# A change to a kernel

A Trainium2 kernel in raw Bass. Each change is traced through the code before it is run; then its result is given, and at the end why.

## The inputs

From the reference program:

~~~python
D_MODEL = 1024
BATCH = 1
SEQ = 256
DEPTH = 1
CHUNK = 64
ROPE_THETA = 10000.0
NORM_EPS = 1e-6
MLA_HEADS = 8
MLA_Q_LORA = 384
MLA_KV_LORA = 256
MLA_NOPE = 128
MLA_ROPE = 64
MLA_V = 128
MLA_QK = MLA_NOPE + MLA_ROPE
MLA_Q_BLOCK = 128
DSA_HEADS = 8
DSA_HEAD_DIM = 128
IDX_HEADS = 8
IDX_HEAD_DIM = 64
IDX_ROPE = 32
DSA_TOPK_MAX = 256
DSA_Q_BLOCK = 16
N_BRANCHES = 2
IN_SPLIT_SIZES = (
    MLA_Q_LORA,
    MLA_KV_LORA,
    MLA_ROPE,
    3 * DSA_HEADS * DSA_HEAD_DIM,
    IDX_HEADS * IDX_HEAD_DIM,
    IDX_HEAD_DIM,
    IDX_HEADS,
    N_BRANCHES * D_MODEL,
)
D_IN = (MLA_Q_LORA + MLA_KV_LORA + MLA_ROPE + 3 * DSA_HEADS * DSA_HEAD_DIM
        + IDX_HEADS * IDX_HEAD_DIM + IDX_HEAD_DIM + IDX_HEADS + N_BRANCHES * D_MODEL)
N_EXPERTS = 32
MOE_TOP_K = 4
D_EXPERT = 1024
SWIGLU_LIMIT = 7.0
SWIGLU_ALPHA = 1.702
MOE_BLOCK = 128
kernel_name = "hybrid_mla_dsa_gated_moe_block"
_drawn_inputs = setup_inputs
def setup_inputs(seed: int = 0) -> dict:
    key = jax.random.key(seed)
    ks = jax.random.split(key, 20)
    def w(k, shape, fan_in):
        return jax.random.normal(k, shape, jnp.float32) * (fan_in ** -0.5)
    def gain(k, shape):
        return 1.0 + 0.05 * jax.random.normal(k, shape, jnp.float32)
    def bias(k, shape, scale=0.01):
        return scale * jax.random.normal(k, shape, jnp.float32)
    L = DEPTH
    return {
        "x": jax.random.normal(ks[0], (BATCH, SEQ, D_MODEL), jnp.float32),
        "norm_attn_g": gain(ks[1], (L, D_MODEL)),
        "w_in": w(ks[2], (L, D_MODEL, D_IN), D_MODEL),
        "q_lora_g": gain(ks[3], (L, MLA_Q_LORA)),
        "kv_lora_g": gain(ks[4], (L, MLA_KV_LORA)),
        "w_uq": w(ks[5], (L, MLA_Q_LORA, MLA_HEADS * MLA_QK), MLA_Q_LORA),
        "w_uk": w(ks[6], (L, MLA_KV_LORA, MLA_HEADS * MLA_NOPE), MLA_KV_LORA),
        "w_uv": w(ks[7], (L, MLA_KV_LORA, MLA_HEADS * MLA_V), MLA_KV_LORA),
        "w_o_mla": w(ks[8], (L, MLA_HEADS * MLA_V, D_MODEL), MLA_HEADS * MLA_V),
        "w_o_dsa": w(ks[9], (L, DSA_HEADS * DSA_HEAD_DIM, D_MODEL), DSA_HEADS * DSA_HEAD_DIM),
        "b_gate": bias(ks[10], (L, N_BRANCHES * D_MODEL), 0.1),
        "w_out": w(ks[11], (L, D_MODEL, D_MODEL), D_MODEL),
        "norm_ffn_g": gain(ks[12], (L, D_MODEL)),
        "w_router": w(ks[13], (L, D_MODEL, N_EXPERTS), D_MODEL),
        "b_router": bias(ks[14], (L, N_EXPERTS)),
        "w_gate_up": w(ks[15], (L, N_EXPERTS, D_MODEL, 2 * D_EXPERT), D_MODEL),
        "b_gate_up": bias(ks[16], (L, N_EXPERTS, 2 * D_EXPERT)),
        "w_down": w(ks[17], (L, N_EXPERTS, D_EXPERT, D_MODEL), D_EXPERT),
        "b_down": bias(ks[18], (L, N_EXPERTS, D_MODEL)),
        "norm_final_g": gain(ks[19], (D_MODEL,)),
    }
def setup_inputs(seed=0):
    import zlib
    import numpy as np
    out = dict(_drawn_inputs(seed))
    spreads = {}
    factors = {'q_lora_g': 2.893, 'b_gate_up': 8.0, 'b_down': 8.0}
    for name, (base, spread) in spreads.items():
        noise = np.random.default_rng([zlib.crc32(name.encode()), seed]).standard_normal(out[name].shape)
        drawn = base * np.exp(spread * noise) if base else spread * noise
        out[name] = __import__('jax').numpy.asarray(drawn.astype(out[name].dtype))
    for name, factor in factors.items():
        out[name] = (out[name] * factor).astype(out[name].dtype)
    return out
~~~

## The kernel

This version passes the check below. Parts that the changes do not touch are left out, as marked.

~~~python
import concourse.bass as bass
from concourse import mybir
from contextlib import ExitStack
D_MODEL = 1024
SEQ = 256
CHUNK = 64
NORM_EPS = 1e-6
ROPE_THETA = 10000.0
HEADS = 8
HD = 128
Q_LORA = 384
KV_LORA = 256
MLA_ROPE = 64
MLA_QK = HD + MLA_ROPE
IDX_HEADS = 8
IDX_DIM = 64
IDX_ROPE = 32
TOP_K = SEQ // 4
N_EXPERTS = 32
MOE_TOP_K = 4
D_EXPERT = 1024
SWIGLU_LIMIT = 7.0
SWIGLU_ALPHA = 1.702
P = 128
T = SEQ // P
KD = D_MODEL // P
COLS = 512
W_LAT = Q_LORA + KV_LORA + MLA_ROPE
W_IDX = IDX_HEADS * IDX_DIM + IDX_DIM + IDX_HEADS
C_QKV = W_LAT
C_IDX = C_QKV + 3 * HEADS * HD
C_GATE = C_IDX + W_IDX
D_IN = C_GATE + 2 * D_MODEL
LATC = W_LAT // 2
IDXC = W_IDX // 2
SLOTS = 64
ASSIGNED = SEQ * MOE_TOP_K
MAX_EXTRA = (ASSIGNED - 1) // SLOTS
EXTRA_COLS = 16
assert MAX_EXTRA < EXTRA_COLS
MASKED = -(2.0 ** 100)
TAKEN = -(2.0 ** 127)
RING = 6
RINGW = 4096
CONST = {}
_at = 0
for _name, _w in (("ident", P), ("cos_d", T * HD), ("sin_d", T * HD), ("cos_m", T * MLA_ROPE),
                  ("sin_m", T * MLA_ROPE), ("cos_i", T * IDX_ROPE), ("sin_i", T * IDX_ROPE),
                  ("chunk_mask", 3 * P), ("before", P), ("ones", P), ("slot_no", SLOTS),
                  ("extra_base", EXTRA_COLS), ("extra_no", EXTRA_COLS), ("row_of", 4 * SLOTS)):
    CONST[_name] = (_at, _w)
    _at += _w
CONST_W = _at
def hybrid_block_kernel(nc, x, norm_attn_g, w_in, q_lora_g, kv_lora_g, w_uq, w_uk, w_uv, w_o_mla, w_o_dsa,
# ... lines 55 to 58 left out
    ALU = mybir.AluOpType
    ACT = mybir.ActivationFunctionType
    AX = mybir.AxisListType.X
# ... lines 62 to 72 left out
    dn_v = w_down.rearrange("a e (h p k) n -> (a e) h p k n", h=2, k=4)
    bgu_v = b_gate_up.rearrange("a e (n c) -> (a e) n c", c=COLS)
    bdn_v = b_down.rearrange("a e n -> (a e) n")
    READER = {"lat0": "lat01", "lat1": "lat11", "idx0": "idx01", "idx1": "idx11", "uqn": "qn3", "uqr": "qr1",
              "ukv": "vm11"}
    READER.update({f"qkv{c}": (f"qk{c}1" if c < 4 else f"v{c - 4}1") for c in range(6)})
    READER.update({f"gate{c}": f"gate{c}1" for c in range(4)})
    READER.update({f"{u}{c}": f"{n}{c}1" for u, n in (("oa", "ya"), ("ob", "yb"), ("wo", "xo")) for c in range(2)})
    UNITS = list(READER)
    DMAS = {"uqn": 3, "uqr": 3, "ukv": 2}
    NU = len(UNITS)
    loaded = [0] * RING
    UNIT = {}
    for n, name in enumerate(UNITS):
        s = n % RING
        loaded[s] += 16 * DMAS.get(name, 1)
        UNIT[name] = (s, loaded[s], UNITS[n - RING] if n >= RING else None)
    LOADS, PLACES, PERIOD = 6, 9, 3
    GU_LOADS = 4
    freed = [(NU + j) % RING for j in range(RING)]
    SPARE_A, SPARE_B, SPARE_C = RING, RING + 1, RING + 2
    ORDER = [SPARE_A, SPARE_B] + freed + [SPARE_C]
    LAST_FRONT = {s: READER[UNITS[NU - RING + j]] for j, s in enumerate(freed)}
# ... lines 96 to 103 left out
    QK = [(c, t) for c in range(4) for t in range(T)]
# ... lines 105 to 109 left out
    NH = 2 * HEADS
    BETWEEN = {1 + 2 * n: ("v", n // T, n % T) for n in range(2 * T)}
# ... lines 112 to 117 left out
    for t in range(T):
        tiles += [f"mT{t}{q}" for q in range(2)] + [f"xo{c}{t}" for c in range(2)]
        if t == T - 1:
            tiles[-1:-1] = ["nT00", "nT01"]
    tiles += ["logits", "nT10", "nT11", "rank", "count", "gT"]
    NBANK = 8
    ROUTING = {"logits": 7, "nT10": 4, "nT11": 5, "rank": 5, "count": 4, "gT": 6}
    TILE, USES = {}, [0] * NBANK
# ... lines 126 to 129 left out
    with ExitStack() as ctx:
        def sb(name, cols, parts=P, dt=fp32):
            return ctx.enter_context(nc.sbuf_tensor(name, [parts, cols], dt))
        def sem(name):
            return ctx.enter_context(nc.semaphore(name))
# ... lines 135 to 144 left out
        mem_lt = sb("mem_lt", 1280)
        roped = sb("roped", 3 * COLS)
        rot_a = sb("rot_a", COLS)
        rot_b = sb("rot_b", COLS)
        att = sb("att", 7 * 3 * P)
        kr_pad = sb("kr_pad", T * 3 * MLA_ROPE)
        ki_pad = sb("ki_pad", T * 3 * IDX_DIM)
# ... lines 152 to 157 left out
        N_ATT, N_LAT, N_FFN, N_OUT = 0, T, 3 * T, 4 * T
# ... lines 159 to 161 left out
        table_i = sb("table_i", 2 * EXTRA_COLS, 1, i32)
        def const(name, t=None):
            a, w = CONST[name]
            if t is None:
                return cst[:, a:a + w]
            w //= T
            return cst[:, a + t * w:a + (t + 1) * w]
        ident = const("ident")
        X = resid[:, :].rearrange("p (t d) -> p t d", t=T)
        HT = hT_m[:, :].rearrange("p (k n) -> p k n", k=KD)
        H = mem_q[:, :].rearrange("p (t d) -> p t d", t=T)
        QI = mem_q[:, 0:1024].rearrange("p (g n) -> p g n", g=4)
        QT = mem_q[:, :].rearrange("p (h n) -> p h n", h=HEADS)
        IDX = mem_k[:, 0:T * W_IDX].rearrange("p (t d) -> p t d", t=T)
        KI = mem_k[:, 1280:1280 + 2 * SEQ].rearrange("p (e n) -> p e n", e=2)
        KT = mem_k[:, :].rearrange("p (h n) -> p h n", h=HEADS)
        gain_ffn = mem_k[:, 0:D_MODEL]
        gain_out = mem_lt[:, 0:D_MODEL]
        LAT = mem_v[:, 0:T * W_LAT].rearrange("p (t d) -> p t d", t=T)
        VD = mem_v[:, :].rearrange("p (t d) -> p t d", t=T)
        MG = VD
        HN = VD
        QN = mem_qn[:, :].rearrange("p (h n) -> p h n", h=HEADS)
        lora_gain = mem_qr[:, 0:Q_LORA + KV_LORA]
        QR = mem_qr[:, :].rearrange("p (g n) -> p g n", g=4)
        gain_attn = mem_kv[:, 0:D_MODEL]
        KN = mem_kv[:, 0:2048].rearrange("p (h n) -> p h n", h=HEADS)
        VM = mem_kv[:, 2048:4096].rearrange("p (t d) -> p t d", t=T)
        G = mem_kv[:, :].rearrange("p (t d) -> p t d", t=T)
        gate_bias = [mem_qr[:, 0:COLS], mem_qr[:, COLS:2 * COLS], mem_lt[:, 0:COLS], mem_lt[:, COLS:2 * COLS]]
        LT = mem_lt[:, :].rearrange("p (k n) -> p k n", k=5)
        KR = krT[:, :].rearrange("p (e n) -> p e n", e=2)
        S = [att[:, 3 * P * b:3 * P * (b + 1)] for b in range(2)]
        PR = [att[:, 3 * P * (2 + b):3 * P * (3 + b)] for b in range(3)]
        PT = [att[:, 3 * P * (5 + b):3 * P * (6 + b)] for b in range(2)]
        RELU = [att[:, COLS * b:COLS * (b + 1)] for b in range(2)]
        q_rot = [att[:, COLS * (2 + t):COLS * (3 + t)] for t in range(T)]
        w_rt = att[:, 0:KD * N_EXPERTS].rearrange("p (k n) -> p k n", k=KD)
        b_rt = att[:, KD * N_EXPERTS:(KD + 1) * N_EXPERTS]
        XG = att[:, 512:1024]
        XGT = att[:, 1024:1536].rearrange("p (k s) -> p k s", k=4)
        GC = att[:, 1536:2048]
        AC = att[:, 2048:2560]
        junk = att[:, 1536:2560]
        SG = roped[:, 0:512]
        Y_0 = roped[:, 0:512]
        ACT_T = roped[:, 512:1024].rearrange("p (k s) -> p k s", k=4)
        BIAS = roped[:, 1024:1536]
        Y = rot_b[:, :]
        PGT = mem_qr[:, 0:512].rearrange("p (h n) -> p h n", h=2)
        GP = mem_qr[:, 512:640].rearrange("p (t s) -> p t s", t=T)
        PG = mem_qr[:, 640:1024].rearrange("p (t s) -> p t s", t=T)
        place = [(r[:, 0:RINGW // 2], r[:, RINGW // 2:RINGW]) for r in ring]
        place += [(mem_kv[:, 0:2048], mem_kv[:, 2048:4096]), (mem_q[:, :], mem_qn[:, :]), (hT_m[:, :], mem_k[:, :])]
        whole = [r[:, :] for r in ring] + [mem_kv[:, :], None, None]
        def by_te(ap):
            return ap.rearrange("p (t e) -> p t e", t=T)
        TE = T * N_EXPERTS
        LGE, CH, GT_, R1, DX, IX, U2, VG = [krT[:, n * TE:(n + 1) * TE] for n in range(8)]
        _r = [0]
        def small(cols):
            _r[0] += cols
            return score[:, _r[0] - cols:_r[0]]
        LPAD, LREP = [small(T * (N_EXPERTS + MOE_TOP_K)) for _ in range(2)]
        REP = small(T * 8)
        nmx, gs, grs, W1, GW = [small(T) for _ in range(5)]
        NB, EXTRA_END, EXTRA_AT = [small(N_EXPERTS) for _ in range(3)]
        assert _r[0] <= 3 * P
        ET = GC
        ER = sel_mask[:, 0:EXTRA_COLS + 1]
        LGE3, CH3, GT3, R13, DX3, LPAD3, LREP3, REP3 = [by_te(a) for a in (LGE, CH, GT_, R1, DX, LPAD, LREP, REP)]
        LG3 = LPAD3[:, :, 0:N_EXPERTS]
        kr_pad3 = kr_pad[:, :].rearrange("p (t d) -> p t d", t=T)
        ki_pad3 = ki_pad[:, :].rearrange("p (t d) -> p t d", t=T)
        bank = [ctx.enter_context(nc.psum_tensor(f"bank{b}", [P, COLS], fp32)) for b in range(NBANK)]
        BG, BL, BY, BM = bank[4], bank[5], bank[6], bank[7]
        def ps(name):
            return bank[TILE[name][0]]
        unit_loaded = [sem(f"unit_loaded{s}") for s in range(RING)]
        load_used = [sem(f"load_used{j}") for j in range(LOADS)]
        psum_full = [sem(f"psum_full{b}") for b in range(NBANK)]
        psum_emptied = [sem(f"psum_emptied{b}") for b in range(NBANK)]
        const_in = sem("const_in")
        ident_in = sem("ident_in")
        x_in = [sem(f"x_in{t}") for t in range(T)]
        gain_in = sem("gain_in")
        lora_in = sem("lora_in")
        gate_bias_in = sem("gate_bias_in")
        router_in = sem("router_in")
        out_gain_in = sem("out_gain_in")
        b_down_in = sem("b_down_in")
        bias_in = sem("bias_in")
        squares = sem("squares")
        means = sem("means")
        roots = sem("roots")
        rstd_ready = sem("rstd_ready")
        h_ready = sem("h_ready")
        lat_ready = sem("lat_ready")
        idx_roped = sem("idx_roped")
        kr_roped = sem("kr_roped")
        tok_roped = sem("tok_roped")
        relu_used = sem("relu_used")
        masked = sem("masked")
        exped = sem("exped")
        normed = sem("normed")
        gate_sig = sem("gate_sig")
        merged = sem("merged")
        resid_done = sem("resid_done")
        hf_ready = sem("hf_ready")
        hn_ready = sem("hn_ready")
        logits_in = sem("logits_in")
        router_exp = sem("router_exp")
        chosen = sem("chosen")
        table = sem("table")
        gates_in = sem("gates_in")
        pads_zero = sem("pads_zero")
        zeroed = sem("zeroed")
        dve_step = sem("dve_step")
        p_ready = sem("p_ready")
        pg_ready = sem("pg_ready")
        xg_ps = sem("xg_ps")
        xg_sb = sem("xg_sb")
        xgT_ps = sem("xgT_ps")
        xgT_sb = sem("xgT_sb")
        bias_used = sem("bias_used")
        h_done = sem("h_done")
        clipped = sem("clipped")
# ... lines 289 to 303 left out
        def wait_full(eng, name):
            b, n = TILE[name]
            eng.wait_ge(psum_full[b], n + 1)
        def wait_sb(eng, name):
            b, n = TILE[name]
            eng.wait_ge(psum_emptied[b], n + 1)
        def emptied(name):
            return psum_emptied[TILE[name][0]]
        def full(name):
            return psum_full[TILE[name][0]]
        def loads_landed(m, r, j):
            n = LOADS * r + j
            s = ORDER[n % PLACES]
            each = 16 if whole[s] is not None else 32
            before = loaded[s] if s < RING else 0
            return s, before + each * (n // PLACES + 1) + each * 2 * m
        def over_extra(eng, prepare, item, n_extra):
            with eng.If(n_extra > 0):
                prepare()
                with eng.Fori(0, MAX_EXTRA) as q:
                    with eng.If(q < n_extra):
                        item(q)
        def over_extra_by_period(eng, prepare, item, n_extra):
            m0, r0 = divmod(N_EXPERTS, PERIOD)
            with eng.If(n_extra > 0):
                prepare()
                with eng.Fori(0, MAX_EXTRA // PERIOD) as g:
                    for k in range(PERIOD):
                        dm, r = divmod(r0 + k, PERIOD)
                        with eng.If(g * PERIOD + k < n_extra):
                            item(g + (m0 + dm), r, g * PERIOD + k)
        def load_n_extra(eng):
            eng.wait_ge(table, 1)
            return eng.value_load(table_i[0:1, EXTRA_COLS:EXTRA_COLS + 1], min_val=0, max_val=MAX_EXTRA)
        def row(v):
            return v.rearrange("a n -> (a n)").partition_broadcast(P)
        def tok(t):
            return slice(t * P, (t + 1) * P)
        @block.sync
        def _(sp):
            def load(name, parts):
                slot, _, before = UNIT[name]
                if before:
                    wait_full(sp, READER[before])
                for dst, src in parts(ring[slot]):
                    sp.dma_start(dst, src).then_inc(unit_loaded[slot], 16)
            def cols(view, a, n, k):
                return lambda r: [(r[:, 0:k * n].rearrange("p (k n) -> p k n", k=k), view[:, :, a:a + n])]
            for t in range(T):
                sp.dma_start(X[:, t, :], x_v[:, t, :]).then_inc(x_in[t], 16)
            for c in range(2):
                load(f"lat{c}", cols(w_in_v, c * LATC, LATC, KD))
            for c in range(2):
                load(f"idx{c}", cols(w_in_v, C_IDX + c * IDXC, IDXC, KD))
            load("uqn", lambda r: [(r[:, k * 1024:(k + 1) * 1024].rearrange("p (h c) -> p h c", c=HD),
                                    uq_v[:, k, :, 0:HD]) for k in range(3)])
            load("uqr", lambda r: [(r[:, k * 512:(k + 1) * 512].rearrange("p (h c) -> p h c", c=MLA_ROPE),
                                    uq_v[:, k, :, HD:MLA_QK]) for k in range(3)])
            load("ukv", lambda r: [(r[:, v * 2048:(v + 1) * 2048].rearrange("p (k n) -> p k n", k=2), w)
                                   for v, w in enumerate((uk_v, uv_v))])
            for c in range(6):
                load(f"qkv{c}", cols(w_in_v, C_QKV + c * COLS, COLS, KD))
            for c in range(4):
                load(f"gate{c}", cols(w_in_v, C_GATE + c * COLS, COLS, KD))
            for n, v in (("oa", oa_v), ("ob", ob_v), ("wo", wo_v)):
                for c in range(2):
                    load(f"{n}{c}", cols(v, c * COLS, COLS, KD))
            def item_load(r, j, e):
                s = ORDER[(LOADS * r + j) % PLACES]
                if j < GU_LOADS:
                    src, k = gu_v[e, j // 2, :, 2 * (j % 2):2 * (j % 2) + 2, :], 2
                else:
                    src, k = dn_v[e, j - GU_LOADS, :, :, :], 4
                src = src.rearrange("e p k n -> p (e k) n")
                if whole[s] is not None:
                    sp.dma_start(whole[s].rearrange("p (k n) -> p k n", k=k), src).then_inc(place_loaded[s], 16)
                else:
                    for h in range(2):
                        sp.dma_start(place[s][h].rearrange("p (k n) -> p k n", k=k // 2),
                                     src[:, h * k // 2:(h + 1) * k // 2, :]).then_inc(place_loaded[s], 16)
            def bias_load(e):
                sp.dma_start(BIAS[0:4, :], bgu_v[e, :, :].rearrange("e n c -> (e n) c")).then_inc(bias_in, 16)
            for n in range(PLACES):
                if ORDER[n] < RING:
                    wait_full(sp, LAST_FRONT[ORDER[n]])
                elif ORDER[n] == SPARE_C:
                    wait_full(sp, "logits")
                    sp.wait_ge(hf_ready, 2 * T)
                else:
                    wait_sb(sp, f"yb1{T - 1}")
                if n == LOADS:
                    sp.wait_ge(zeroed, 3)
                    bias_load(slice(0, 1))
                i, j = divmod(n, LOADS)
                item_load(i, j, slice(i, i + 1))
            def item(i, r, e, first=0):
                for j in range(first, LOADS):
                    if j == 0:
                        sp.wait_ge(h_done, i - 1)
                    elif j == 1:
                        sp.wait_ge(load_used[4], i - 1)
                    elif j == 2:
                        sp.wait_ge(y_ps, i - 1)
                    else:
                        sp.wait_ge(load_used[j - 3], i)
                    if j == 3:
                        sp.wait_ge(bias_used, i)
                        bias_load(e)
                    item_load(r, j, e)
            item(1, 1, slice(1, 2), 3)
            item(2, 2, slice(2, 3))
            with sp.Fori(1, N_EXPERTS // PERIOD) as m:
                for r in range(PERIOD):
                    item(m * PERIOD + r, r, bass.ds(m * PERIOD + r, 1))
            for i in range(N_EXPERTS - N_EXPERTS % PERIOD, N_EXPERTS):
                item(i, i % PERIOD, slice(i, i + 1))
            def extra(m, r, q):
                e = sp.value_load(table_i[0:1, bass.ds(q, 1)], min_val=0, max_val=N_EXPERTS - 1)
                item(q + N_EXPERTS, r, bass.ds(e, 1))
            over_extra_by_period(sp, lambda: None, extra, load_n_extra(sp))
            for t in range(T):
                sp.wait_ge(out_ready, t + 1)
                sp.dma_start(out_v[:, t, :], X[:, t, :]).then_inc(stored, 16)
            sp.wait_ge(stored, 16 * T)
        @block.gpsimd
        def _(pool):
            nc.gpsimd.memset(kr_pad[:, :], 0.0).then_inc(pads_zero, 1)
            nc.gpsimd.memset(ki_pad[:, :], 0.0).then_inc(pads_zero, 1)
            wait_sb(pool, f"yb1{T - 1}")
            nc.gpsimd.memset(BIAS[:, :], 0.0).then_inc(zeroed, 1)
            nc.gpsimd.memset(PG[:, :, :], 0.0).then_inc(zeroed, 1)
            nc.gpsimd.memset(Y_0, 0.0).then_inc(zeroed, 1)
            pool.wait_ge(zeroed, 3)
            for h in range(2):
                pool.dma_start(Y_0[SLOTS * h:SLOTS * h + N_EXPERTS, :], bdn_v[:, h * COLS:(h + 1) * COLS])\
                    .then_inc(b_down_in, 16)
            pool.wait_ge(b_down_in, 32)
        @block.scalar
        def _(act):
            act.dma_start(gain_attn, row(norm_attn_g)).then_inc(gain_in, 16)
            act.dma_start(cst[:, 0:P], consts[:, 0:P]).then_inc(ident_in, 16)
            act.dma_start(cst[:, P:CONST_W], consts[:, P:CONST_W]).then_inc(const_in, 16)
            act.dma_start(lora_gain[:, 0:Q_LORA], row(q_lora_g)).then_inc(lora_in, 16)
            act.dma_start(lora_gain[:, Q_LORA:Q_LORA + KV_LORA], row(kv_lora_g)).then_inc(lora_in, 16)
            n_squares = [0]
            def square(dst, src, junk):
                if n_squares[0]:
                    act.wait_ge(squares, n_squares[0])
                nc.scalar.activation(junk, src, ACT.Square, accum_out=dst).then_inc(squares, 1)
                n_squares[0] += 1
            def roots_of(n, a, b):
                act.wait_ge(means, n)
                nc.scalar.activation(root[:, a:b], msq[:, a:b], ACT.Sqrt).then_inc(roots, 1)
            def evacuate(name, dst, src, scale=None):
                wait_full(act, name)
                if scale is None:
                    ins = nc.scalar.activation(dst, src, ACT.Copy)
                else:
                    ins = nc.scalar.activation(dst, src, ACT.Identity, scale=scale)
                ins.then_inc(emptied(name), 1)
            def blocks(name, k=4):
                return ps(name)[:, 0:k * P].rearrange("p (k n) -> p k n", k=k)
            for t in range(T):
                act.wait_ge(x_in[t], 16)
                square(ssq[:, N_ATT + t:N_ATT + t + 1], X[:, t, :], VM[:, 0, :])
            for t in range(T):
                for q in range(2):
# ... lines 471 to 473 left out
            def att_scale(t):
                return rstd[:, N_ATT + t:N_ATT + t + 1]
# ... lines 476 to 479 left out
            for t in range(T):
                a = N_LAT + t
                square(ssq[:, a:a + 1], LAT[:, t, 0:Q_LORA], att[:, 0:Q_LORA])
                square(ssq[:, a + T:a + T + 1], LAT[:, t, Q_LORA:Q_LORA + KV_LORA], att[:, 0:KV_LORA])
            roots_of(2, N_LAT, N_LAT + 2 * T)
            for c in range(2):
# ... lines 486 to 516 left out
            for s in range(NH + 2):
# ... lines 518 to 524 left out
                if s >= 2:
                    evacuate(f"pT{s - 2}", PT[s % 2], ps(f"pT{s - 2}")[:, 0:3 * P])
                if s in BETWEEN and BETWEEN[s][0] == "v":
                    _, c, t = BETWEEN[s]
                    evacuate(f"v{c}{t}", VD[:, t, c * COLS:(c + 1) * COLS], ps(f"v{c}{t}")[:, :], att_scale(t))
# ... lines 530 to 561 left out
            def gathered(item):
                act.wait_ge(xg_ps, item + 1)
                nc.scalar.activation(XG, BM[:, :], ACT.Copy).then_inc(xg_sb, 1)
                act.wait_ge(xgT_ps, item + 1)
                nc.scalar.activation(XGT, BY[:, :].rearrange("p (k s) -> p k s", k=4), ACT.Copy).then_inc(xgT_sb, 1)
            gathered(0)
            def item(i, last=False):
                act.wait_ge(clipped, i + 1)
                nc.scalar.activation(SG, GC, ACT.Sigmoid, scale=SWIGLU_ALPHA).then_inc(sig, 1)
                if not last:
                    gathered(i + 1)
                act.wait_ge(actT_ps, i + 1)
                nc.scalar.activation(ACT_T, BM[:, :].rearrange("p (k s) -> p k s", k=4), ACT.Copy).then_inc(actT_sb, 1)
                act.wait_ge(y_ps, i + 1)
                nc.scalar.activation(Y, BY[:, :], ACT.Copy).then_inc(y_sb, 1)
# ... lines 577 to 579 left out
            over_extra(act, lambda: gathered(N_EXPERTS), lambda q: item(q + N_EXPERTS), load_n_extra(act))
            nc.scalar.activation(root[:, N_ATT:N_ATT + 1], const("ones")[:, 0:1], ACT.Sqrt)
            for t in range(T):
                act.wait_ge(resid_done, 2 * t + 2)
# ... lines 584 to 587 left out
        def _(pe):
            def claim(name):
                b, n = TILE[name]
                if n:
                    pe.wait_ge(psum_emptied[b], n)
                return bank[b]
            def arrived(name):
                pe.wait_ge(unit_loaded[UNIT[name][0]], UNIT[name][1])
                return ring[UNIT[name][0]]
            def transposes(name, sources):
                o = claim(name)
                for n, src in enumerate(sources):
                    last = nc.tensor.transpose(o[:, n * P:(n + 1) * P], src, ident)
                last.then_inc(full(name), 1)
            def product(o, lhs, rhs, kk):
                for k in range(kk):
                    last = nc.tensor.matmul(o, lhs(k), rhs(k), start=(k == 0), stop=(k == kk - 1))
                return last
            def chunk(unit, name, a, width=COLS):
                w = arrived(unit)[:, 0:KD * width].rearrange("p (k n) -> p k n", k=KD)
                for t in range(T):
                    o = claim(f"{name}{t}")
                    product(o[:, 0:width], lambda k: a[:, k, tok(t)], lambda k: w[:, k, :], KD)\
                        .then_inc(full(f"{name}{t}"), 1)
            def one(name, unit, c, t, a, width=COLS):
                w = arrived(unit)[:, 0:KD * width].rearrange("p (k n) -> p k n", k=KD)
                o = claim(f"{name}{c}{t}")
                product(o[:, 0:width], lambda k: a[:, k, tok(t)], lambda k: w[:, k, :], KD)\
                    .then_inc(full(f"{name}{c}{t}"), 1)
            def turned(name, a, t):
                for q in range(2):
                    transposes(f"{name}{t}{q}", [a[:, t, (4 * q + b) * P:(4 * q + b + 1) * P] for b in range(4)])
            def turned_in(name, t):
                for q in range(2):
                    wait_sb(pe, f"{name}{t}{q}")
# ... lines 623 to 665 left out
            for t in range(T):
                pe.wait_ge(idx_roped, t + 1)
                transposes(f"qiT{t}", [roped[:, t * COLS + g * P:t * COLS + (g + 1) * P] for g in range(4)])
            transposes("kiT", [ki_pad3[:, t, a:a + P] for t in range(T) for a in (IDX_DIM, 0)])
            for t in range(T):
# ... lines 671 to 681 left out
            for n in range(len(QK) + 1):
# ... lines 683 to 687 left out
                if n:
                    pe.wait_ge(tok_roped, T + n)
                    a = COLS * ((n + 1) % 3)
                    transposes("qkT%d%d" % QK[n - 1], [roped[:, a + g * P:a + (g + 1) * P] for g in range(4)])
            wait_sb(pe, "qkT%d%d" % QK[-1])
            for s in range(NH + 3):
                if s < NH:
                    h = s % HEADS
                    o = claim(f"s{s}")
                    for t in range(T):
                        w = P * (t + 1)
                        ot = o[:, t * P:t * P + w]
                        if s < HEADS:
                            nc.tensor.matmul(ot, QN[:, h, tok(t)], KN[:, h, 0:w], start=True, stop=False)
                            last = nc.tensor.matmul(ot, QR[:, h // 2, tok(t)], KR[:, h % 2, 0:w], start=False, stop=True)
                        else:
                            last = nc.tensor.matmul(ot, QT[:, h, tok(t)], KT[:, h, 0:w], start=True, stop=True)
                    last.then_inc(full(f"s{s}"), 1)
# ... lines 706 to 708 left out
                if s >= 3:
                    h = (s - 3) % HEADS
                    v = (VM if s - 3 < HEADS else VD)
                    if s - 3 == HEADS:
                        wait_sb(pe, "v11")
# ... lines 714 to 719 left out
                if s in BETWEEN:
                    kind, c, t = BETWEEN[s]
                    one(kind, f"qkv{4 + c}" if kind == "v" else f"gate{c}", c, t, HT)
            for h in range(NH):
                wait_sb(pe, f"o{h}")
# ... lines 725 to 728 left out
            for t in range(T):
                pe.wait_ge(merged, 2 * t + 2)
                turned("mT", MG, t)
                turned_in("mT", t)
# ... lines 733 to 738 left out
            pe.wait_ge(router_in, 32)
            o = claim("logits")
            for t in range(T):
                for k in range(KD):
# ... lines 743 to 747 left out
                    last = nc.tensor.matmul(o[:, t * N_EXPERTS:(t + 1) * N_EXPERTS], HT[:, k, tok(t)], w_rt[:, k, :],
                                            start=(k == 0), stop=(k == KD - 1))
            last.then_inc(full("logits"), 1)
            pe.wait_ge(chosen, 1)
            o = claim("rank")
            for t in range(T):
                ot = o[:, t * N_EXPERTS:(t + 1) * N_EXPERTS]
                for b in range(t + 1):
                    last = nc.tensor.matmul(ot, const("ones") if b < t else const("before"), CH3[:, b, :],
                                            start=(b == 0), stop=(b == t))
            last.then_inc(full("rank"), 1)
            o = claim("count")
            product(o[:, 0:N_EXPERTS], lambda b: const("ones"), lambda b: CH3[:, b, :], T).then_inc(full("count"), 1)
            def gates_turned(o):
                for h in range(2):
                    for t in range(T):
                        a = SLOTS * (1 - h)
                        last = nc.tensor.transpose(o[:, (T * h + t) * P:(T * h + t + 1) * P], PG[:, t, a:a + P], ident)
                return last
            def gather(item):
                pe.wait_ge(p_ready, item + 1)
                for t in range(T):
                    for h in range(2):
                        last = nc.tensor.matmul(BM[SLOTS * h:SLOTS * (h + 1), :], GP[:, t, :],
                                                HN[:, t, h * COLS:(h + 1) * COLS], start=(t == 0), stop=(t == T - 1))
                last.then_inc(xg_ps, 1)
            def turn_rows(item):
                pe.wait_ge(xg_sb, item + 1)
                pe.wait_ge(pgT_sb, item + 1)
                rows = XG.rearrange("p (c k) -> p k c", k=4)
                for k in range(4):
                    last = nc.tensor.transpose(BY[:, k * P:(k + 1) * P], rows[:, k, :], ident)
                last.then_inc(xgT_ps, 1)
            def scatter(start=False, stop=False):
                for t in range(T):
                    for h in range(2):
                        ins = nc.tensor.matmul(bank[2 * t + h][:, :], PGT[:, h, tok(t)], Y, start=start, stop=stop)
                    if stop:
                        ins.then_inc(acc_done, 1)
            wait_sb(pe, "logits")
            pe.wait_ge(hn_ready, T)
            gather(0)
            pe.wait_ge(gates_in, 1)
            gates_turned(claim("gT")).then_inc(full("gT"), 1)
            turn_rows(0)
            for b in range(6):
                pe.wait_ge(psum_emptied[b], USES[b])
            def scatter_last(i):
                pe.wait_ge(y_sb, i + 1)
                pe.wait_ge(pgT_sb, i + 1)
                scatter(start=isinstance(i, int) and i == 0)
                pe.wait_ge(pg_ready, i + 1)
                gates_turned(BY).then_inc(pgT_ps, 1)
            def item(m, r, last=False):
                i = m * PERIOD + r
                def landed(j):
                    s, value = loads_landed(m, r, j)
                    pe.wait_ge(place_loaded[s], value)
                    return place[s]
                pe.wait_ge(xgT_sb, i + 1)
                for j in range(GU_LOADS):
                    if j == GU_LOADS - 1:
                        pe.wait_ge(bias_in, i * 16 + 16)
                        for n in range(4):
                            ins = nc.tensor.matmul((BG, BL)[n // 2][SLOTS * (n % 2):SLOTS * (n % 2 + 1), :],
                                                   const("row_of")[:, n * SLOTS:(n + 1) * SLOTS], BIAS,
                                                   start=False, stop=False)
                        ins.then_inc(bias_used, 1)
                    w = landed(j)
                    for k in range(2):
                        lhs = XGT[:, 2 * (j % 2) + k, SLOTS * (j // 2):SLOTS * (j // 2 + 1)]
                        for n in range(4):
                            ins = nc.tensor.matmul((BG, BL)[n // 2][SLOTS * (n % 2):SLOTS * (n % 2 + 1), :], lhs,
                                                   w[k][:, n * COLS:(n + 1) * COLS], start=(j == 0 and k == 0),
                                                   stop=(j == GU_LOADS - 1 and k == 1))
                    ins.then_inc(load_used[j] if j < GU_LOADS - 1 else h_done, 1)
                    if last and j == 1:
                        scatter_last(i)
                if not last:
                    scatter_last(i)
                    gather(i + 1)
                    turn_rows(i + 1)
                pe.wait_ge(act_ready, i + 1)
                rows = AC.rearrange("p (c k) -> p k c", k=4)
                for k in range(4):
                    ins = nc.tensor.transpose(BM[:, k * P:(k + 1) * P], rows[:, k, :], ident)
                ins.then_inc(actT_ps, 1)
                pe.wait_ge(actT_sb, i + 1)
                if last:
                    pe.wait_ge(pgT_sb, i + 2)
                else:
                    pe.wait_ge(xgT_sb, i + 2)
                for h in range(2):
                    w = landed(GU_LOADS + h)
                    for k in range(4):
                        for n in range(2):
                            ins = nc.tensor.matmul(BY[SLOTS * n:SLOTS * (n + 1), :],
                                                    ACT_T[:, k, SLOTS * h:SLOTS * (h + 1)],
                                                    w[k // 2][:, (k % 2) * D_MODEL + n * COLS:(k % 2) * D_MODEL + (n + 1) * COLS],
                                                    start=(h == 0 and k == 0), stop=(h == 1 and k == 3))
                    ins.then_inc(load_used[GU_LOADS] if h == 0 else y_ps, 1)
            for r in range(PERIOD):
                item(0, r)
            with pe.Fori(1, N_EXPERTS // PERIOD) as m:
                for r in range(PERIOD):
                    item(m, r)
            for i in range(N_EXPERTS - N_EXPERTS % PERIOD, N_EXPERTS):
                item(i // PERIOD, i % PERIOD, last=(i == N_EXPERTS - 1))
            n_extra = load_n_extra(pe)
            def prepare():
                gather(N_EXPERTS)
                pe.wait_ge(y_sb, N_EXPERTS + 1)
                turn_rows(N_EXPERTS)
# ... lines 861 to 865 left out
        def _(dve):
            steps = [0]
            def step(ins):
                steps[0] += 1
                ins.then_inc(dve_step, 1)
                dve.wait_ge(dve_step, steps[0])
            def norm_scale(n, n_squares, *parts):
                dve.wait_ge(squares, n_squares)
                for a, b, width in parts:
                    last = nc.vector.tensor_scalar(msq[:, a:b], ssq[:, a:b], 1.0 / width, NORM_EPS, ALU.mult, ALU.add)
                last.then_inc(means, 1)
                dve.wait_ge(roots, n)
                a, b = parts[0][0], parts[-1][1]
                nc.vector.reciprocal(rstd[:, a:b], root[:, a:b]).then_inc(rstd_ready, 1)
                dve.wait_ge(rstd_ready, n)
            def rotate(dst, src, cos, sin, groups, half, freed=None, done=None, scale=1.0):
                w = 2 * half
                a = rot_a[:, 0:groups * w].rearrange("p (g d) -> p g d", g=groups)
                b = rot_b[:, 0:groups * w].rearrange("p (g d) -> p g d", g=groups)
                c = cos.unsqueeze(1).to_broadcast([P, groups, w])
                s = sin.unsqueeze(1).to_broadcast([P, groups, w])
                lo, hi = slice(0, half), slice(half, w)
                nc.vector.scalar_tensor_tensor(a, src, scale, c, ALU.mult, ALU.mult)
                nc.vector.scalar_tensor_tensor(b[:, :, lo], src[:, :, hi], scale, s[:, :, lo], ALU.mult, ALU.mult)
                ins = nc.vector.scalar_tensor_tensor(b[:, :, hi], src[:, :, lo], scale, s[:, :, hi], ALU.mult, ALU.mult)
                if freed:
                    ins.then_inc(freed[0], 1)
                    dve.wait_ge(*freed)
                else:
                    step(ins)
                ins = nc.vector.tensor_tensor(dst, a, b, ALU.add)
                if done:
                    ins.then_inc(done[0], 1)
                    dve.wait_ge(*done)
                else:
                    step(ins)
            def freed_at(name):
                return (emptied(name), TILE[name][1] + 1)
# ... lines 904 to 916 left out
            for t in range(T):
                rotate(kr_pad3[:, t, MLA_ROPE:2 * MLA_ROPE].unsqueeze(1), LAT[:, t, W_LAT - MLA_ROPE:W_LAT].unsqueeze(1),
                       const("cos_m", t), const("sin_m", t), 1, MLA_ROPE // 2, done=(kr_roped, t + 1))
            dve.wait_ge(pads_zero, 2)
            for c in range(2):
                for t in range(T):
                    wait_sb(dve, f"idx{c}{t}")
            for t in range(T):
                kq = ki_pad3[:, t, IDX_DIM:2 * IDX_DIM].unsqueeze(1)
                ki = IDX[:, t, IDX_HEADS * IDX_DIM:(IDX_HEADS + 1) * IDX_DIM].unsqueeze(1)
                rotate(kq[:, :, 0:IDX_ROPE], ki[:, :, 0:IDX_ROPE], const("cos_i", t), const("sin_i", t), 1, IDX_ROPE // 2)
                nc.vector.tensor_copy(kq[:, :, IDX_ROPE:IDX_DIM], ki[:, :, IDX_ROPE:IDX_DIM])
                qd = roped[:, t * COLS:(t + 1) * COLS].rearrange("p (h d) -> p h d", d=IDX_DIM)
                qi = IDX[:, t, 0:IDX_HEADS * IDX_DIM].rearrange("p (h d) -> p h d", d=IDX_DIM)
                nc.vector.tensor_copy(qd[:, :, IDX_ROPE:IDX_DIM], qi[:, :, IDX_ROPE:IDX_DIM])
                nc.vector.tensor_scalar(wi[:, t * IDX_HEADS:(t + 1) * IDX_HEADS], IDX[:, t, (IDX_HEADS + 1) * IDX_DIM:W_IDX],
                                        IDX_HEADS ** -0.5, None, ALU.mult)
                rotate(qd[:, :, 0:IDX_ROPE], qi[:, :, 0:IDX_ROPE], const("cos_i", t), const("sin_i", t), IDX_HEADS,
                       IDX_ROPE // 2, done=(idx_roped, t + 1))
            for t in range(T):
                n = f"qr{t}"
                wait_full(dve, n)
                rotate(q_rot[t].rearrange("p (h d) -> p h d", d=MLA_ROPE),
                       ps(n)[:, :].rearrange("p (h d) -> p h d", d=MLA_ROPE), const("cos_m", t), const("sin_m", t),
                       HEADS, MLA_ROPE // 2, freed_at(n), (tok_roped, t + 1))
            for t in range(T):
                keys = P * (t + 1)
                sc = score[:, t * P:t * P + keys]
                for g in range(4):
                    u = 4 * t + g
                    wait_sb(dve, f"raw{t}{g}")
                    for e in range(2):
                        r = RELU[u % 2][:, e * keys:(e + 1) * keys]
                        w = wi[:, t * IDX_HEADS + 2 * g + e:t * IDX_HEADS + 2 * g + e + 1]
                        if g == 0 and e == 0:
                            ins = nc.vector.tensor_scalar(sc, r, w, None, ALU.mult)
                        else:
                            ins = nc.vector.scalar_tensor_tensor(sc, r, w, sc, ALU.mult, ALU.add)
                        if e == 0:
                            step(ins)
                        else:
                            ins.then_inc(relu_used, 1)
                            dve.wait_ge(relu_used, u + 1)
            step(nc.vector.tensor_tensor(score[:, :], score[:, :], const("chunk_mask"), ALU.add))
            def select(t):
                sc = score[:, t * P:t * P + P * (t + 1)]
                for _ in range(TOP_K // 8):
                    step(nc.vector.max(top8[:, :], sc))
                    step(nc.vector.match_replace(sc, top8[:, :], sc, TAKEN))
                step(nc.vector.tensor_scalar(sel_mask[:, t * P:t * P + P * (t + 1)], sc, TAKEN, MASKED,
                                             ALU.not_equal, ALU.mult))
            for n, (c, t) in enumerate(QK):
                name = f"qk{c}{t}"
                if n:
                    wait_full(dve, "qkT%d%d" % QK[n - 3] if n >= 3 else f"qiT{n - 1}")
                wait_full(dve, name)
                a = COLS * ((n + 2) % 3)
                rotate(roped[:, a:a + COLS].rearrange("p (h d) -> p h d", d=HD),
                       ps(name)[:, :].rearrange("p (h d) -> p h d", d=HD), const("cos_d", t), const("sin_d", t),
                       COLS // HD, HD // 2, freed_at(name), (tok_roped, T + n + 1),
                       rstd[:, N_ATT + t:N_ATT + t + 1])
                if n < T:
                    select(n)
            for s in range(NH + 3):
                if s < NH:
                    n = f"s{s}"
                    wait_full(dve, n)
                    nc.vector.scalar_tensor_tensor(S[s % 2], ps(n)[:, 0:3 * P],
                                                   (MLA_QK if s < HEADS else HD) ** -0.5,
                                                   const("chunk_mask") if s < HEADS else sel_mask[:, :],
                                                   ALU.mult, ALU.add).then_inc(emptied(n), 1)
# ... lines 988 to 1013 left out
            for t in range(T):
# ... lines 1015 to 1020 left out
                for c in range(2):
# ... lines 1022 to 1028 left out
                    dve.wait_ge(*freed_at(f"ya{c}{t}"))
                    nc.vector.tensor_tensor(m, m, rot_a[:, :], ALU.add).then_inc(merged, 1)
                    dve.wait_ge(merged, 2 * t + c + 1)
            dve.wait_ge(gain_in, 32)
            for t in range(T):
# ... lines 1034 to 1042 left out
            nc.vector.memset(LPAD3[:, :, N_EXPERTS:], TAKEN)
            wait_full(dve, "logits")
            for t in range(T):
                ins = nc.vector.scalar_tensor_tensor(LG3[:, t, :], ps("logits")[:, t * N_EXPERTS:(t + 1) * N_EXPERTS],
                                                     rstd[:, N_FFN + t:N_FFN + t + 1], b_rt, ALU.mult, ALU.add)
            ins.then_inc(emptied("logits"), 1)
            dve.wait_ge(*freed_at("logits"))
            for t in range(T):
                ins = nc.vector.max(REP3[:, t, :], LG3[:, t, :])
# ... lines 1052 to 1063 left out
            def te(ap, t, e):
                return ap[:, bass.ds(e + t * N_EXPERTS, 1)]
            def one_hot(item, done):
                for t in range(T):
                    ins = nc.vector.tensor_scalar(GP[:, t, :], const("slot_no"), te(R1, t, item), None, ALU.is_equal)
                ins.then_inc(done, 1)
# ... lines 1070 to 1076 left out
            step(ins)
            dve.wait_ge(zeroed, 2)
            nc.vector.tensor_copy(PG[:, :, SLOTS:SLOTS + N_EXPERTS], GT3).then_inc(gates_in, 1)
            def gated(item, done):
                for t in range(T):
                    ins = nc.vector.tensor_scalar(PG[:, t, SLOTS:2 * SLOTS], const("slot_no"), te(R1, t, item),
                                                  te(GT_, t, item), ALU.is_equal, ALU.mult)
                ins.then_inc(done, 1)
# ... lines 1085 to 1087 left out
            step(nc.vector.scalar_tensor_tensor(NB, cnt, 2 * SLOTS + 0.5, NB, ALU.is_gt, ALU.add))
            nc.vector.scalar_tensor_tensor(NB, cnt, 3 * SLOTS + 0.5, NB, ALU.is_gt, ALU.add).then_inc(emptied("count"), 1)
            dve.wait_ge(*freed_at("count"))
            wait_full(dve, "gT")
# ... lines 1092 to 1106 left out
            EXTRA_STEPS = 4
            def extra_route(q):
                at = [0]
                def do(ins):
                    at[0] += 1
                    ins.then_inc(extra_step, 1)
                    dve.wait_ge(extra_step, q * EXTRA_STEPS + at[0])
# ... lines 1114 to 1120 left out
            def extra_one_hot():
                for t in range(T):
                    ins = nc.vector.tensor_scalar(GP[:, t, :], const("slot_no"), W1[:, t:t + 1], None, ALU.is_equal)
                ins.then_inc(p_ready, 1)
            def extra_gated():
                for t in range(T):
                    ins = nc.vector.tensor_scalar(PG[:, t, SLOTS:2 * SLOTS], const("slot_no"), W1[:, t:t + 1],
                                                  GW[:, t:t + 1], ALU.is_equal, ALU.mult)
                ins.then_inc(pg_ready, 1)
            def gates_in_sbuf(i):
                dve.wait_ge(pgT_ps, i + 1)
                nc.vector.tensor_copy(PGT, BY[:, :].rearrange("p (h n) -> p h n", h=2)).then_inc(pgT_sb, 1)
            def swiglu(i):
                dve.wait_ge(h_done, i + 1)
                nc.vector.tensor_scalar(GC, BG[:, :], SWIGLU_LIMIT, None, ALU.min).then_inc(clipped, 1)
                nc.vector.tensor_scalar(AC, BL[:, :], SWIGLU_LIMIT, -SWIGLU_LIMIT, ALU.min, ALU.max)
                dve.wait_ge(sig, i + 1)
                nc.vector.tensor_tensor(GC, GC, SG, ALU.mult).then_inc(glu_done, 1)
                dve.wait_ge(glu_done, i + 1)
                nc.vector.scalar_tensor_tensor(AC, AC, 1.0, GC, ALU.add, ALU.mult).then_inc(act_ready, 1)
# ... lines 1141 to 1148 left out
            def prepare():
                extra_route(0)
                dve.wait_ge(xg_ps, N_EXPERTS)
                extra_one_hot()
                extra_gated()
            def extra(q):
                i = q + N_EXPERTS
                extra_route(q + 1)
                dve.wait_ge(xg_ps, i + 1)
                extra_one_hot()
                swiglu(i)
                gates_in_sbuf(i)
                extra_gated()
# ... lines 1162 to 1172 left out
def constants(np):
    c = {"ident": np.eye(P), "ones": np.ones((P, P))}
    pos = np.arange(SEQ, dtype=np.float32).reshape(T, P, 1)
    def tables(rot, key):
        half = rot // 2
        freq = np.float32(ROPE_THETA) ** (-np.arange(half, dtype=np.float32) / np.float32(half))
        ang = (pos * freq.astype(np.float32)).astype(np.float32)
        cos, sin = np.cos(ang), np.sin(ang)
        c["cos_" + key] = np.concatenate([cos, cos], -1).transpose(1, 0, 2).reshape(P, -1)
        c["sin_" + key] = np.concatenate([-sin, sin], -1).transpose(1, 0, 2).reshape(P, -1)
# ... lines 1183 to 1189 left out
    c["slot_no"] = np.tile(np.arange(1, SLOTS + 1), (P, 1))
    c["extra_base"] = np.tile(np.arange(EXTRA_COLS) * SLOTS, (P, 1))
    c["extra_no"] = np.tile(np.arange(EXTRA_COLS), (P, 1))
    c["row_of"] = (q == np.arange(4 * SLOTS)[None] // SLOTS) * 1.0
    return np.ascontiguousarray(np.concatenate([c[n] for n in CONST], 1).astype(np.float32))
_INS = ['x', 'norm_attn_g', 'w_in', 'q_lora_g', 'kv_lora_g', 'w_uq', 'w_uk', 'w_uv', 'w_o_mla', 'w_o_dsa',
        'b_gate', 'w_out', 'norm_ffn_g', 'w_router', 'b_router', 'w_gate_up', 'b_gate_up', 'w_down',
        'b_down', 'norm_final_g']
def kernel(**inputs):
# ... lines 1199 to 1204 left out
    for name in _INS:
        a = _np.ascontiguousarray(inputs[name])
        arrays[f"in_{name}"] = a
        args.append(nc.dram_tensor(f"in_{name}", a.shape, _mybir.dt.from_np(a.dtype), kind="ExternalInput").ap())
    a = constants(_np)
    arrays["in_consts"] = a
    args.append(nc.dram_tensor("in_consts", a.shape, _mybir.dt.from_np(a.dtype), kind="ExternalInput").ap())
    o = nc.dram_tensor("out_0", (1, SEQ, D_MODEL), _mybir.dt.float32, kind="ExternalOutput").ap()
# ... lines 1213 to 1215 left out
~~~

## The check

Each version is built for the chip and then run in the instruction-level simulator with its race detector on. The run must end, and the outputs must be finite and agree with the reference within bounds. A version can fail by a data race, a semaphore race, a deadlock, NaN or inf, wrong values, a read of memory that it has not written, or a refusal by the build. The simulator fills memory that was never written with NaN and refuses most reads of bytes that still belong to an earlier tile. The race detector takes semaphore waits and drains, with what follows from them, as order. Queue order serves between TensorE's matmuls and transposes, except in the row-tile case below; on another engine it does not order a compute instruction's write after an earlier compute instruction's read, whatever the distance. It also counts as data races, when nothing orders them, two engines on one PSUM bank and 32-partition quadrant, reads included; two matmuls from different row tiles of one tiling mode into one bank and quadrant; and two Pool instructions in which different Q7 cores both read or both write the same 16 partitions, the cores being counted from each operand's start partition. A wait on an engine's compute instruction covers its earlier compute instructions. Most reads of SBUF or PSUM bytes last written under another tensor's name are refused, padding included.

## Change 1, to the kernel above

~~~diff
--- before.py
+++ after.py
@@ -206,7 +206,7 @@
         SG = roped[:, 0:512]
         Y_0 = roped[:, 0:512]
         ACT_T = roped[:, 512:1024].rearrange("p (k s) -> p k s", k=4)
-        BIAS = roped[:, 1024:1536]
+        BIAS = [roped[:, 1024:1536], rot_a[:, :], att[:, 0:512]]
         Y = rot_b[:, :]
         PGT = mem_qr[:, 0:512].rearrange("p (h n) -> p h n", h=2)
         GP = mem_qr[:, 512:640].rearrange("p (t s) -> p t s", t=T)
@@ -381,8 +381,8 @@
                     for h in range(2):
                         sp.dma_start(place[s][h].rearrange("p (k n) -> p k n", k=k // 2),
                                      src[:, h * k // 2:(h + 1) * k // 2, :]).then_inc(place_loaded[s], 16)
-            def bias_load(e):
-                sp.dma_start(BIAS[0:4, :], bgu_v[e, :, :].rearrange("e n c -> (e n) c")).then_inc(bias_in, 16)
+            def bias_load(r, e):
+                sp.dma_start(BIAS[r][0:4, :], bgu_v[e, :, :].rearrange("e n c -> (e n) c")).then_inc(bias_in, 16)
             for n in range(PLACES):
                 if ORDER[n] < RING:
                     wait_full(sp, LAST_FRONT[ORDER[n]])
@@ -393,7 +393,7 @@
                     wait_sb(sp, f"yb1{T - 1}")
                 if n == LOADS:
                     sp.wait_ge(zeroed, 3)
-                    bias_load(slice(0, 1))
+                    bias_load(0, slice(0, 1))
                 i, j = divmod(n, LOADS)
                 item_load(i, j, slice(i, i + 1))
             def item(i, r, e, first=0):
@@ -407,8 +407,11 @@
                     else:
                         sp.wait_ge(load_used[j - 3], i)
                     if j == 3:
-                        sp.wait_ge(bias_used, i)
-                        bias_load(e)
+                        if isinstance(i, int) and i < PERIOD:
+                            sp.wait_ge(zeroed, i + 3)
+                        else:
+                            sp.wait_ge(bias_used, i - 2)
+                        bias_load(r, e)
                     item_load(r, j, e)
             item(1, 1, slice(1, 2), 3)
             item(2, 2, slice(2, 3))
@@ -430,13 +433,17 @@
             nc.gpsimd.memset(kr_pad[:, :], 0.0).then_inc(pads_zero, 1)
             nc.gpsimd.memset(ki_pad[:, :], 0.0).then_inc(pads_zero, 1)
             wait_sb(pool, f"yb1{T - 1}")
-            nc.gpsimd.memset(BIAS[:, :], 0.0).then_inc(zeroed, 1)
+            nc.gpsimd.memset(BIAS[0], 0.0).then_inc(zeroed, 1)
             nc.gpsimd.memset(PG[:, :, :], 0.0).then_inc(zeroed, 1)
             nc.gpsimd.memset(Y_0, 0.0).then_inc(zeroed, 1)
             pool.wait_ge(zeroed, 3)
             for h in range(2):
                 pool.dma_start(Y_0[SLOTS * h:SLOTS * h + N_EXPERTS, :], bdn_v[:, h * COLS:(h + 1) * COLS])\
                     .then_inc(b_down_in, 16)
+            pool.wait_ge(merged, 2 * T)
+            nc.gpsimd.memset(BIAS[1], 0.0).then_inc(zeroed, 1)
+            wait_sb(pool, "logits")
+            nc.gpsimd.memset(BIAS[2], 0.0).then_inc(zeroed, 1)
             pool.wait_ge(b_down_in, 32)
         @block.scalar
         def _(act):
@@ -810,7 +817,7 @@
                         pe.wait_ge(bias_in, i * 16 + 16)
                         for n in range(4):
                             ins = nc.tensor.matmul((BG, BL)[n // 2][SLOTS * (n % 2):SLOTS * (n % 2 + 1), :],
-                                                   const("row_of")[:, n * SLOTS:(n + 1) * SLOTS], BIAS,
+                                                   const("row_of")[:, n * SLOTS:(n + 1) * SLOTS], BIAS[r],
                                                    start=False, stop=False)
                         ins.then_inc(bias_used, 1)
                     w = landed(j)
~~~

### Trace

1. Hunks in order.
 - `BIAS` becomes three buffers: `roped[:, 1024:1536]`, `rot_a[:, :]`, `att[:, 0:512]`, each [128, 512] fp32.
 - `bias_load(r, e)` writes rows 0:4 of `BIAS[r]` and increments `bias_in` by 16.
 - The preload becomes `bias_load(0, slice(0, 1))`, after `zeroed` 3.
 - The j == 3 wait changes from `bias_used >= i` to `zeroed >= i + 3` for i = 1, 2, and to `bias_used >= i - 2` otherwise.
 - Pool zeroes `BIAS[0]`, later `BIAS[1]` after `merged` 4, and `BIAS[2]` after `logits` is emptied. `zeroed` now ends at 5.
 - PE reads `BIAS[r]` in the bias matmul. Its wait, `bias_in >= i * 16 + 16`, is unchanged.

2. Shapes and engines. `rot_a = sb("rot_a", COLS)` has exactly 512 columns, and `att` has 2688. The matmul reads K = 128 rows and N = 512, one PSUM bank. The new memsets write fp32 in SBUF, which Pool can do. No new allocation is made.

3. Is `rot_a` free at `merged >= 4`? Its last printed use is `tensor_tensor(m, m, rot_a[:, :], ALU.add).then_inc(merged, 1)`, and with T = 2 there are four such increments. The increment sits on the reader, so the memset follows that read. Later printed DVE code does not name `rot_a`, and `Y` is `rot_b`. `extra_route` and the norm lines are partly left out; nothing printed conflicts.

4. Is `att[:, 0:512]` free when `logits` is emptied? `w_rt` is columns 0:256 and `b_rt` 256:288. The DVE instruction reading `b_rt` carries `emptied("logits")`, and it comes after `wait_full`, so PE's reads of `w_rt` are done too. `XG` begins at 512, `GC` at 1536, `AC` at 2048 and `junk` at 1536, none of which overlaps. The earlier `S` and `RELU` uses precede the router load over the same bytes. This region holds up.

5. Who writes all 128 rows that PE reads? Item 0: the memset, then SP's `zeroed` 3, then the DMA. Item 1: SP's `zeroed` 4 covers the `rot_a` memset. Item 2: `zeroed` 5 covers the `att` one. PE then sees the memset through the DMA's completion, provided that `bias_in` really proves that DMA. Later items rewrite only rows 0:4, and rows 4:128 stay zero.

6. Buffer reuse. Load 3 goes into `BIAS[0]` after `bias_used >= 1`, which item 0's bias matmuls raise. Load 16 (r = 1) waits for 14, meaning item 13 has read the same buffer. Load 31 (r = 1) waits for 29, covering item 28. PE's `m * PERIOD + r` gives the same r. In the extra items SP uses `divmod(r0 + k, PERIOD)` with r0 = 2, so item 32 takes r = 2. PE's matching extra lines are left out. Overwriting before a read is closed by the i - 2 wait.

7. Can the new waits deadlock? `zeroed` 5 needs the logits emptied by DVE, which needs none of SP's item 1 or 2 loads: the router is loaded elsewhere, and `over_extra` comes later. Pool's `b_down_in` wait is last and its DMAs were issued beforehand. No cycle appears.

8. Now the semaphore: how many bias DMAs can be in flight on `bias_in`? The removed `bias_used >= i` proved that item i - 1's bias matmuls had run, which themselves followed PE's `bias_in >= 16 * i`. So load i - 1 had landed before load i was issued. With the change, does any remaining SP wait prove the same?

9. First trip. SP issues load 0 at n == LOADS, then the preload for items 0 and 1 ends. `item(1, 1, slice(1, 2), 3)` starts at j = 3: `sp.wait_ge(load_used[0], 1)`, then `zeroed >= 4`, then load 1. On PE, `load_used[0]` is raised by item 0's j = 0 matmuls, whereas `pe.wait_ge(bias_in, i * 16 + 16)` stands at j == 3 of that item, three groups later. Before j = 0 PE waited only on `xgT_sb` and `place_loaded`, neither of which follows load 0's completion. Thus load 1 can be issued while load 0 is in flight, and both add to `bias_in`.

10. Does queue order on SP save it? The Trainium skill's DMA page says completion is not FIFO per issuing engine, and that with two DMAs in flight sharing one semaphore, a wait for the first's count can pass on the second's early engine completions. PE's wait for 16 in item 0 may therefore be met by increments of load 1 mixed with those of load 0.

11. The shape makes this concrete. The destination is 4 rows, so the outer dimension allows k of at most 4. By the same page's rule the issuing sequencer writes the remaining 16 - k at once. With load 0 issued, the count goes to at least 12; issuing load 1 alone adds at least 12 more, giving at least 24. That passes 16 with neither set of data landed. The large weight loads before load 1 make load 0 likely to be finished in time, but no wait orders it.

12. Middle trip, i = 16. SP's waits are `h_done >= 15`, `load_used[4] >= 15`, `y_ps >= 15`, `load_used[0] >= 16` and `bias_used >= 14`. `h_done` 15 means item 14 finished its gate/up products, so load 14 landed. `load_used[0]` 16 means item 15's j = 0 matmuls ran, before item 15's wait for 256. Load 15 is unproven when load 16 is issued. PE's wait for 256 can be reached by part of load 15 plus part of load 16.

13. Last main trip, i = 31. `h_done >= 30` covers load 29 and `load_used[0] >= 31` covers only item 30's first group. Load 30 stays unproven, so the same overlap persists; the extra items use the same code.

14. Could `load_used[0]` or `place_loaded` prove the bias indirectly? `landed(0)` of item 15 waits for a weight DMA on another semaphore. A semaphore count proves only the DMAs that increment it, so the gap remains.

15. Weighing. The buffers, zeroing and reuse distances are consistent. The certain fault in the ordering is `bias_in`: two unordered DMAs increment it while PE waits for an intermediate total, already at items 0 and 1. A data race on `BIAS[r]` rows 0:4 is the consequence of that same gap, but the ambiguous wait comes first. The forecast is a semaphore race on `bias_in`.

Verdict before the run: it fails with a semaphore race (chance of passing: 4 in 100).

### Result

The version failed with a semaphore race.

~~~text
SemaphoreRace: PE (I-1938) waits for semaphore $138 bias_in >= 16, which can be met by SP (I-114) (incremented it to 16) and also by SP (I-124) (incremented it to 32): on hardware the wait may pass after either.
~~~

## Trying a fix

Step 9 found this: SP (I-114) is load 0, SP (I-124) load 1, and PE (I-1938) item 0's wait for 16 on bias_in. Each `BIAS` buffer needs its own count: the existing `bias_used` wait then orders successive loads of one buffer and keeps the prefetch.

~~~diff
--- before.py
+++ after.py
@@ -251,5 +251,5 @@
         out_gain_in = sem("out_gain_in")
         b_down_in = sem("b_down_in")
-        bias_in = sem("bias_in")
+        bias_in = [sem(f"bias_in{r}") for r in range(PERIOD)]
         squares = sem("squares")
         means = sem("means")
@@ -383,5 +383,5 @@
                                      src[:, h * k // 2:(h + 1) * k // 2, :]).then_inc(place_loaded[s], 16)
             def bias_load(r, e):
-                sp.dma_start(BIAS[r][0:4, :], bgu_v[e, :, :].rearrange("e n c -> (e n) c")).then_inc(bias_in, 16)
+                sp.dma_start(BIAS[r][0:4, :], bgu_v[e, :, :].rearrange("e n c -> (e n) c")).then_inc(bias_in[r], 16)
             for n in range(PLACES):
                 if ORDER[n] < RING:
@@ -815,5 +815,5 @@
                 for j in range(GU_LOADS):
                     if j == GU_LOADS - 1:
-                        pe.wait_ge(bias_in, i * 16 + 16)
+                        pe.wait_ge(bias_in[r], m * 16 + 16)
                         for n in range(4):
                             ins = nc.tensor.matmul((BG, BL)[n // 2][SLOTS * (n % 2):SLOTS * (n % 2 + 1), :],
~~~

Item m * PERIOD + r is load m + 1 of `BIAS[r]`, so PE waits for 16 * (m + 1). The next load there follows `bias_used >= i - 2`, hence PE's previous wait on that semaphore. Two semaphores are added, which should fit in the 256 on the core, of which some are reserved. PE's left-out extra lines likely call `item` with the same m and r. A left-out use of `bias_in`, `rot_a` or `att[:, 0:512]` could still fail; a pass is likely. Chance of passing: 88 in 100.

The patched version passed the check.

The run confirms that one count per buffer removes the ambiguity, though the patched version was not run on a chip. This cures the fault, costs two more semaphores and gives up no part of the change. The message does not name the loads: I-114 as load 0 and I-124 as load 1 is likely. That PE's extra items pass the same m and r was a guess at left-out lines. The printed `def item(m, r, last=False)` makes it likely, and the pass tests it only if the run had extra items.

## Why change 1 failed

The rule is in the message and on the Trainium skill's DMA page: two DMAs in flight on one semaphore can meet a wait before the first has landed. Before the change, `sp.wait_ge(bias_used, i)` protected these lines: it held load i until item i - 1's bias matmuls, which follow PE's wait for load i - 1.

By that page a chip can be harmed too: with k = 4 the sequencer writes 12 at once per DMA, 24 for two, above 16 with no data landed (not run).

The trace in hindsight. The forecast of the trace was right. Step 9 decided it, with steps 8, 10 and 11 giving the lost wait and the count 12 + 12 = 24.
Step 9's "Before j = 0 PE waited only on `xgT_sb` and `place_loaded`" holds only inside `item`: before it the code also has `pe.wait_ge(gates_in, 1)`, `hn_ready` and other waits, though no printed one proves load 0.
Item 14's own wait for 240 can likewise pass on part of load 15. So can item 29's, for 480, on part of load 30.
Step 14's "A semaphore count proves only the DMAs that increment it" is false as a rule: by step 8 `bias_used`, which no DMA increments, proved load i - 1 before the change. The gap it names is real.
Steps 3 and 6 rest partly on left-out lines. The data race of step 15 comes from the same gap and did not show in the patched version. The pass settles the buffer and zeroing doubts for the checker only.

To carry over. When a wait is loosened to let DMAs run further ahead, check whether the old wait also kept a single DMA in flight on the completion semaphore. Separate buffers sharing one semaphore leave the consumer's count ambiguous where a later load is ordered neither after the consumer's wait nor after the increments that the wait counts.
